# A change to a kernel

A Trainium2 kernel in raw Bass. Each change is traced through the code before it is run; then its result is given, and at the end why.

## The inputs

From the reference program:

~~~python
D_MODEL = 1024
BATCH = 1
SEQ = 256
DEPTH = 2
HEAD_DIM = 64
NSA_HEADS = 8
NSA_GROUPS = 2
NSA_HPG = NSA_HEADS // NSA_GROUPS
CMP_LEN = 32
CMP_STRIDE = 16
CMP_HIDDEN = 256
SEL_BLK = 64
N_SEL = 16
WINDOW = 512
DSA_HEADS = 8
DSA_KV_RANK = 128
IDX_HEADS = 8
IDX_DIM = 64
DSA_TOPK = 256
DIFF_HEADS = 8
DIFF_DIM = 64
D_FF = 4 * D_MODEL
NUM_BUCKETS = 32
MAX_DISTANCE = 128
REL_HEADS = NSA_HEADS + DSA_HEADS
QBLK = 128
N_EVEN = (DEPTH + 1) // 2
N_ODD = DEPTH // 2
ALPHA = (2 * DEPTH) ** 0.25
BETA = (8 * DEPTH) ** -0.25
NEG_INF = -1e30
BIG = 1e9
EPS = 1e-5
NSA_Q = NSA_HEADS * HEAD_DIM
NSA_KV = 2 * NSA_GROUPS * HEAD_DIM
NSA_GATE = NSA_HEADS * 3
DSA_Q = DSA_HEADS * HEAD_DIM
EVEN_SIZES = (NSA_Q, NSA_KV, NSA_KV, NSA_KV, NSA_GATE, DSA_Q, DSA_KV_RANK, IDX_HEADS * IDX_DIM, IDX_DIM, IDX_HEADS)
EVEN_IN = sum(EVEN_SIZES)
EVEN_OUT = NSA_Q + DSA_HEADS * HEAD_DIM
ODD_IN = 3 * DIFF_HEADS * 2 * DIFF_DIM
ODD_OUT = DIFF_HEADS * 2 * DIFF_DIM
DEPTH_2 = 1
CONV_W = 5
def setup_inputs(seed=0):
    out = dict(first_inputs(seed))
    for name, value in second_inputs(seed + 1).items():
        if name != "x":
            out[name + "_2"] = value
    return out
def setup_inputs(seed=0):
    import zlib
    import numpy as np
    out = dict(_drawn_inputs(seed))
    spreads = {}
    factors = {'nsa_pe_k': 19.988,
     'dsa_kv_norm': 8.0,
     'diff_subln': 8.0,
     'dn_out_norm_2': 11.687,
     'q_norm_2': 27.356,
     'k_norm_2': 27.284,
     'norm_mix_post_2': 3.6,
     'norm_mlp_pre_2': 13.642,
     'norm_mlp_post_2': 51.804}
    for name, (base, spread) in spreads.items():
        noise = np.random.default_rng([zlib.crc32(name.encode()), seed]).standard_normal(out[name].shape)
        drawn = base * np.exp(spread * noise) if base else spread * noise
        out[name] = __import__('jax').numpy.asarray(drawn.astype(out[name].dtype))
    for name, factor in factors.items():
        out[name] = (out[name] * factor).astype(out[name].dtype)
    return out
~~~

## The kernel

This version passes the check below. Parts that the changes do not touch are left out, as marked.

~~~python
import math
from contextlib import ExitStack
from functools import partial
import numpy as np
import concourse.bass as bass
from concourse import mybir
F32 = mybir.dt.float32
F32R = mybir.dt.float32r
ALU = mybir.AluOpType
ACT = mybir.ActivationFunctionType
AX_X = mybir.AxisListType.X
ROOTS = "natural_log_exp_and_others"
# ... lines 13 to 57 left out
    at = np.where(dist >= 0, t5_bucket(dist), NUM_BUCKETS)
# ... lines 59 to 113 left out
    def at(self, *name):
        return self.told.get(name, (None, 1)) if self.counting else self.told[name]
# ... lines 116 to 127 left out
    def at(self, name, times=1):
        return self.sems.get(name), 16 * times
# ... lines 130 to 158 left out
        self.at, self.top = 0, 0
# ... lines 160 to 213 left out
        at, n = at_n
        w = w[:, at * n:at * n + n, :]
    return np.ascontiguousarray(w).reshape(P, -1)
def program(nc, I, out):
    ctx = ExitStack()
    with ctx:
        mem = Memory(nc)
        pe, act, vec, pool = (Signal(nc, ctx, n) for n in ("tensor", "scalar", "vector", "gpsimd"))
# ... lines 222 to 320 left out
        after = late_at + (6 + 2 * LEVELS) * P
# ... lines 322 to 1307 left out
        def feature_high(e, by, tag, t, i, dst, halves_, at, rows=P):
# ... lines 1309 to 1311 left out
        def feature_low(e, tag, t, i, dst, halves_, at, rows=P):
# ... lines 1313 to 1691 left out
        mem.at = after_cols
# ... lines 1693 to 1709 left out
        mem.at = two_at
# ... lines 1711 to 1727 left out
        mem.at = phase_base + 4640
# ... lines 1729 to 1735 left out
        o_acc = mem.take("o_acc", QT, 512)
# ... lines 1737 to 1742 left out
        mem.at = after_cols
# ... lines 1744 to 2044 left out
        def by_half(b, rows, n, at=0, groups=4):
# ... lines 2046 to 2052 left out
        before = {(0, 0): (0, 2), (0, 1): (0, 0), (1, 1): (1, 2), (1, 0): (1, 1)}
        def delta_tensor(e, d, t, first):
# ... lines 2055 to 2147 left out
            if real:
                b = ps.take(e, ("o", k), vec, "o_acc", k)
# ... lines 2150 to 2226 left out
        def delta_vector(e, d, t, first):
# ... lines 2228 to 2230 left out
            n_levels = LEVELS if real else 4
            gc, e_tot, e_gc, e_last, bg = (st[:, i, :] for i in range(5))
            beta = ba[0:C, t, 4 * d:4 * d + 4]
            parts, near, far, xs, ws = halves_of(k, B, C, real, back)
            N = HALF if real else C
            level = lambda l, back_, r: wide(half_masks[r, JOIN * back_ + l, 0:N])
            e.wait_ge(*act.at("e_tot_in", k))
            e.tensor_tensor(e_tot[0:C], e_tot[0:C], gc[0:C], ALU.subtract).then_inc(*vec.up("e_tot", k))
            e.wait_ge(*act.at("e_gc", k))
            e.tensor_tensor(bg[0:C], e_gc[0:C], beta, ALU.mult).then_inc(*vec.up("bg", k))
            yield
            Rv = ps.of(("R", k))[:, :].rearrange("p (h c) -> p h c", h=4)
            e.wait_ge(*pe.at("R", k))
            for h in range(4):
                e.scalar_tensor_tensor(B["a"][0:C, h, 0:C], Rv[0:C, h, 0:C], gc[0:C, h:h + 1], masks[0:C, 2 + back, 0:C],
                                       ALU.subtract, ALU.max).then_inc(*vec.up())
                if real:
                    e.scalar_tensor_tensor(B["qk"][0:C, h, 0:C], Rv[0:C, h, 0:C], gc[0:C, h:h + 1], masks[0:C, 4 + back, 0:C],
                                           ALU.subtract, ALU.min).then_inc(*vec.up())
            vec.also("R", k)
            yield
            K = ps.of(("K", k))
            e.wait_ge(*act.at("a", k))
            e.wait_ge(*pe.at("K", k))
            for h in range(4):
                e.scalar_tensor_tensor(B["a"][0:C, h, 0:C], K[0:C, h * P:h * P + C], beta[:, h:h + 1], B["a"][0:C, h, 0:C],
                                       ALU.mult, ALU.mult).then_inc(*vec.up())
            vec.also("a", k)
            yield
            e.wait_ge(*vec.at("a", k))
            for r in parts:
                e.tensor_tensor(xs[r, 0:4, :], B["a"][r, :, r], level(0, 1 - back, r), ALU.mult).then_inc(*vec.up())
            if real:
                e.memset(B["xT"][far, :, near], 0.0).then_inc(*vec.up())
            if k == (0, 2):
                lower_weights(e, OUT2 + 1)
            e.wait_ge(*act.at("aT", k))
            for r in parts:
                e.tensor_tensor(xs[r, 4:8, :], B["aT"][r, :, r], level(0, back, r), ALU.mult).then_inc(*vec.up())
            vec.also("x0", k)
            e.wait_ge(*vec.at("x0", k))
            e.tensor_tensor(xs, half_masks[0:C, 2 * JOIN, 0:N].unsqueeze(1).broadcast_to([C, 8, N]), xs, ALU.subtract).then_inc(
                *vec.up("x", k, 0))
            vec.also("xT", k, 0)
            yield
            for l in range(1, n_levels):
                b = ps.of(("w", k, l))
                e.wait_ge(*pe.at("w", k, l))
                if l == JOIN:
                    e.tensor_copy(ws[far], by_half(b, far, N)).then_inc(*vec.up("w", k, l))
                else:
                    e.tensor_tensor(ws, by_half(b, slice(0, C), N), level(l, 1 - back, slice(0, C)), ALU.mult).then_inc(*vec.up("w", k, l))
                if l == 3 and real:
                    e.tensor_tensor(B["qdec"], B["qdec"], cT[:, 0:4, cols_], ALU.mult).then_inc(*vec.up("qdec", k))
                yield
                b = ps.of(("xT", k, l))
                e.wait_ge(*pe.at("xT", k, l))
                if l == JOIN:
                    e.tensor_scalar(B["xT"][near, :, far], by_half(b, near, N), -1.0, None, ALU.mult).then_inc(*vec.up("xT", k, l))
                elif l == JOIN - 1:
                    e.tensor_tensor(xs[near, 0:4, :], xs[near, 0:4, :], by_half(b, near, N), ALU.subtract).then_inc(*vec.up("x", k, l))
                    for r in parts:
                        e.tensor_tensor(B["xT"][r, :, r], xs[r, 4:8, :], by_half(b, r, N, 4 * HALF), ALU.subtract).then_inc(*vec.up())
                    vec.also("xT", k, l)
                elif l == n_levels - 1:
                    e.tensor_tensor(xs[:, 4:8, :], xs[:, 4:8, :], by_half(b, slice(0, C), N, 4 * HALF), ALU.subtract).then_inc(
                        *vec.up("xT", k, l))
                else:
                    e.tensor_tensor(xs, xs, by_half(b, slice(0, C), N, 0, 8), ALU.subtract).then_inc(*vec.up("x", k, l))
                    vec.also("xT", k, l)
                yield
            if real:
                e.wait_ge(*act.at("qk", k))
                e.wait_ge(*pe.at("qk", k))
                e.tensor_tensor(B["qk"], B["qk"], by_head(ps.of(("qk", k)), P), ALU.mult).then_inc(*vec.up("qk", k))
                yield
            yield
            if real:
                e.wait_ge(*pe.at("o", k))
                b = ps.of(("o", k))[:, :]
# ... lines 2311 to 2316 stand in the diff
            e.wait_ge(*pe.at("s", k))
            if real:
                for h in range(4):
                    e.scalar_tensor_tensor(S[:, h, :], S[:, h, :], e_last[:, h:h + 1], b[:, tok(h)], ALU.mult,
                                           ALU.add).then_inc(*vec.up())
                vec.also("s", k)
# ... lines 2323 to 2329 stand in the diff
                for k, start in [c for c in waiting if c[1] == n]:
                    live.append(chunks(*k, k[1] == 2 or k[0] == k[1]))
                waiting = [c for c in waiting if c[1] > n]
                steps, done, left = (2 if n < 6 or n % 2 else 1), 0, []
                for i, c in enumerate(live):
                    if next(c, "end") != "end":
                        left.append(c)
                    while done * len(live) < steps * (i + 1):
                        next(axial, None)
                        done += 1
                live = left
                n += 1
            for _ in axial:
                pass
        AXIAL = [(pair, t) for pair in range(4) for t in range(QT)]
        def axial_tensor(e):
            for t in range(3):
                r = TT_ROWS[t]
                yield
                yield
                yield
                yield
                if t < 2:
                    if t == 1:
                        keep_running(e, 20, "rot", t)
                    b = ps.take(e, ("aT", t), act, "aT", t)
                    e.wait_ge(*vec.at("rot", t))
                    for i in range(4):
                        m = e.transpose(b[:, tok(i)], rot[:, 2 * i:2 * i + 2, :].rearrange("p a b -> p (a b)"), ident)
                    m.then_inc(*pe.up("aT", t))
                b = ps.take(e, ("akT", t), act, "akT", t)
                e.wait_ge(*vec.at("rot", t))
                e.transpose(b[:, 0:r], rot[0:r, 8:10, :].rearrange("p a b -> p (a b)"), ident[0:r, 0:r]).then_inc(*pe.up("akT", t))
                yield
            for step in range(len(AXIAL) + 2):
                u = step - 2
                if u >= 0:
                    pair, t = AXIAL[u]
                    g = pair // 2
                    if t == 0:
                        ps.take(e, ("heads2", pair), vec, "o", "axial", 4 + pair, hold=True)
                    o = ps.of(("heads2", pair))
                    e.wait_ge(*act.at("paT", u))
                    for kt in range(3):
                        r = TT_ROWS[kt]
                        for i, lo in enumerate(HALVES):
                            m = e.matmul(o[lo, tok(t)], av[0:r, kt, HALVES[g]], paT[u % 2][0:r, i, tok(kt)], start=kt == 0, stop=kt == 2)
                    m.then_inc(*pe.up("avalues", u))
                    if t == 1:
                        pe.also("heads2", pair)
                        ps.give(("heads2", pair))
                    yield
                u = step - 1
                if 0 <= u < len(AXIAL):
                    for i in range(2):
                        z = za[u % 2][:, i, :]
                        b = ps.take(e, ("aturn", u, i), act, "paT", u)
                        e.wait_ge(*act.at("ap", u, i))
                        e.transpose(b[:, 0:P], z[:, 0:P], ident)
                        e.transpose(b[:, P:2 * P], z[:, P:2 * P], ident)
                        e.transpose(b[0:META, 2 * P:3 * P], z[:, SEQ:L2], ident).then_inc(*pe.up("aturn", u, i))
                    yield
                u = step
                if u < len(AXIAL):
                    pair, t = AXIAL[u]
                    for i in range(2):
                        ps.take(e, ("alogits", u, i), act, "ae", u, i)
                    if u == 0:
                        e.wait_ge(*act.at("akT", 2))
                    for i, lo in enumerate(HALVES):
                        e.matmul(ps.of(("alogits", u, i))[:, 0:L2], aT[lo, pair, tok(t)], akT[lo, pair // 2, :],
                                 start=True, stop=True).then_inc(*pe.up("alogits", u, i))
                    yield
        def axial_scalar(e):
            for t in range(3):
                r = TT_ROWS[t]
                h0 = 0 if t < 2 else 8
                e.wait_ge(*(vec.at("rot", t - 1) if t else act.at("aq1")))
                e.activation(sqk[0:r, h0:10, :], aqk[0:r, t, h0:10, :], ACT.Square).then_inc(*act.up("rot_square", t))
                yield
# ... lines 2410 to 2522 left out
        def end_tensor(e):
# ... lines 2524 to 2527 left out
            for t in range(QT):
                b = ps.take(e, ("dn", t), vec, "dn", t)
                e.wait_ge(*vec.at("dn_gated", t))
                for h in range(4):
                    m = e.transpose(b[:, tok(h)], o_acc[:, t, tok(h)], ident)
# ... lines 2533 to 2619 left out
        def end_vector(e):
            for t in range(QT):
                o4 = o_acc[:, t, :].rearrange("p (h c) -> p h c", h=4)
# ... lines 2623 to 2630 left out
                e.tensor_tensor(o_acc[:, t, :], o_acc[:, t, :], z_tok[:, t, :], ALU.mult).then_inc(*vec.up("dn_gated", t))
# ... lines 2632 to 2851 left out
~~~

## The check

Each version is built for the chip and then run in the instruction-level simulator with its race detector on. The run must end, and the outputs must be finite and agree with the reference within bounds. A version can fail by a data race, a semaphore race, a deadlock, NaN or inf, wrong values, a read of memory that it has not written, or a refusal by the build. The simulator fills memory that was never written with NaN and refuses most reads of bytes that still belong to an earlier tile.

## Change 1, to the kernel above

~~~diff
--- before.py
+++ after.py
@@ -2311,6 +2311,7 @@
                 if first:
                     e.tensor_copy(o_acc[:, t, :], b).then_inc(*vec.up("o_acc", k))
                 else:
+                    e.wait_ge(*vec.at("o_acc", (t, t)))
                     e.tensor_tensor(o_acc[:, t, :], o_acc[:, t, :], b, ALU.add).then_inc(*vec.up("o_acc", k))
                     return
             b = ps.of(("s", k))
@@ -2323,7 +2324,7 @@
             else:
                 e.tensor_copy(S, by_head(b, P)).then_inc(*vec.up("s", k))
             yield
-        CHUNKS = (((0, 2), 0), ((1, 2), 0), ((0, 0), 0), ((1, 1), 0), ((0, 1), 4), ((1, 0), 4))
+        CHUNKS = (((0, 2), 0), ((0, 0), 0), ((1, 2), 4), ((1, 1), 4), ((0, 1), 4), ((1, 0), 8))
         def beside_axial(chunks, axial):
             live, waiting, n = [], list(CHUNKS), 0
             while live or waiting:
~~~

### Trace

1. Hunk one adds, in `delta_vector`, a VectorE wait on `vec.at("o_acc", (t, t))` before the add into `o_acc[:, t, :]`. Hunk two rewrites `CHUNKS`: `(0, 0)` moves ahead of `(1, 2)`, the start of `(1, 2)` and `(1, 1)` goes from 0 to 4, `(0, 1)` keeps 4, and `(1, 0)` goes from 4 to 8. No shape or memory offset changes in the printed lines. The issue order of every engine that uses `beside_axial` changes, and with it the order of PSUM takes.

2. Does the new wait name a real event? The producer is `e.tensor_copy(o_acc[:, t, :], b).then_inc(*vec.up("o_acc", k))` with `k` a tuple. `first` is `k[1] == 2 or k[0] == k[1]`, so the copies belong to `(0, 0)` and `(1, 1)`. Chunk `(0, 1)` waits for `("o_acc", (1, 1))` and chunk `(1, 0)` for `("o_acc", (0, 0))`. Both names match.

3. Is that increment issued before the wait on the same VectorE queue? If not, the engine would block for ever. A real chunk in `delta_vector` yields 4 times before the levels. If `LEVELS` is 7, as 128-row chunks suggest, levels 1 to 6 give 12 more, then one after `qk` and one plain yield: 18. The count is the same for first and later chunks whatever `LEVELS` is.
   - `(0, 0)` starts at n=0 and copies at n=18; `(1, 0)` starts at 8 and adds at n=26.
   - `(1, 1)` and `(0, 1)` both start at 4, so copy and add fall in round 22.
   Within a round `for i, c in enumerate(live)` goes by list order. `live.append` keeps `(1, 1)` ahead of `(0, 1)`, and `left` preserves that. The copy is therefore issued first.

4. Does the add read `o_acc[:, 1, :]` too soon after the copy? The two are now one chunk step apart instead of four rounds. After its copy `(1, 1)` issues the four state updates, then `(0, 1)` waits for `pe.at("o", k)`. The Trainium skill says that the VectorE drain does not make a same-engine read-after-write safe and that a semaphore is required. The new `e.wait_ge(*vec.at("o_acc", (t, t)))` stands directly before the add and closes it.

5. State recurrence: `before` makes `(0, 0)` follow `(0, 2)`, `(0, 1)` follow `(0, 0)`, `(1, 1)` follow `(1, 2)` and `(1, 0)` follow `(1, 1)`. The new starts are 0/0, 0/4, 4/4 and 4/8, the same distances as before: 0, 4, 0, 4. In each zero-distance pair the meta chunk comes first in `live`, and it has only four levels (3 loop trips, 6 yields), so it reaches `s` near its 11th yield against 18. No predecessor falls behind its successor.

6. Start filter: could a chunk never start? At n=0, `waiting` keeps starts 4, 4, 4, 8; at n=4 three enter; at n=8 the last enters. The `while live or waiting` loop has live chunks throughout, and n would rise in any case. All six start.

7. Can the PSUM order lock up? At n=0 to 3 two chunks are live where four were; from n=4 five; from n=8 six, since `(0, 2)` lasts to about n=12. The old peak was six from n=4. Axial work per round depends only on `steps`: at n=0 with two live, `done * 2 < 2 * (i + 1)` gives one axial step after each chunk, two in all. The take of `("o", k)` names `vec, "o_acc", k`. In round 22 its new wait depends only on the earlier copy, whose `pe` `o` event comes from the chunk visited earlier in the round. No cycle appears. The bank chooser itself is left out.

8. Buffers: the selection of `B`, `S` and `st` is left out, so sharing between chunks cannot be checked there. Visible waits such as `act.at("e_gc", k)` and `pe.at("R", k)` are keyed by the chunk. `if k == (0, 2): lower_weights(...)` still sits in the first chunk at the same round.

9. Tail: `end_vector` rewrites `o_acc` after both adds in program order. The last two updates are still `(0, 1)` at n=22, then `(1, 0)` at n=26, so the relative order of the final writers is kept; the opening waits there are left out.

10. Weighing: the arithmetic is unchanged and every printed dependency keeps its order. The riskiest new access is the add of `(0, 1)` into `o_acc[:, 1, :]` just behind the copy of `(1, 1)`, closed by the added wait. What remains open is a hidden buffer or bank rotation tied to the old order. The forecast is that the version passes.

Verdict before the run: it passes the check (chance of passing: 77 in 100).

### Result

The version passed the check. It also gave the right result on a Trainium2 chip.

## Why change 1 passed

A near version failed with a data race:

~~~text
RaceCondition: Single-core race (core 0)
READ(o_acc_204) without proper synchronization with prior op WRITE(o_acc_204) which is DVE instruction #1165, but this READ is only synchronized with DVE instructions through #1160.
Prior Instruction I-12401 : DVE TensorCopy wait:S[tensor_delta]>=145 out=[dt.float32@o_acc_204_set+512:[[1024, 128], [1, 512]]] in=[dt.float32@bank6_set:[[512, 128], [1, 512]]]  update:S[vector_delta]++1
[cut]
~~~

From that version to this one:

~~~diff
--- before.py
+++ after.py
@@ -2312,4 +2312,5 @@
                     e.tensor_copy(o_acc[:, t, :], b).then_inc(*vec.up("o_acc", k))
                 else:
+                    e.wait_ge(*vec.at("o_acc", (t, t)))
                     e.tensor_tensor(o_acc[:, t, :], o_acc[:, t, :], b, ALU.add).then_inc(*vec.up("o_acc", k))
                     return
~~~

The reordering could most easily have broken at `o_acc[:, 1, :]`. Under the new `CHUNKS`, `(1, 1)` and `(0, 1)` both start at 4. The copy of `(1, 1)` and the add of `(0, 1)` therefore fall in the same round, with four state updates of `(1, 1)` between them in the printed code.

The near version differs only by lacking `e.wait_ge(*vec.at("o_acc", (t, t)))`. Its message names `DVE TensorCopy` writing `o_acc_204_set+512` as #1165, while the read is synchronized only through #1160. Offset 512 fits t = 1, so the writer is the copy of `(1, 1)`. The message as printed does not name the reader, but the one line that removes the race stands directly before the add, and the add for t = 1 is that of `(0, 1)`.

The deciding rule is in the Trainium skill: VectorE's DRAIN does not make a same-engine read-after-write safe, and a semaphore removes the hazard. The skill also says that one intervening VectorE operation removed the stale read it measured on trn2, but the race detector still reported the near version, with four updates in between. The added wait sits directly before the add and names exactly that copy's increment, already issued on the same queue.

In the kernel before the change, `(1, 1)` started at 0 and `(0, 1)` at 4, so four rounds separated the two. Later cross-engine waits likely covered the copy there; the deciding `delta_tensor` lines are left out. The near version was not run on a chip in what is shown.

The trace in hindsight. Step 4 decided it: it found the one-step distance in round 22 and closed it with the added wait, and step 3 rightly ruled out a self-wait. Recounted: 4 yields, 12 for an assumed `LEVELS` of 7, then 2, make 18; so copy and add meet at n=22, and the other pair at 18 and 26. The live peaks of five and six and the start distances 0, 4, 0, 4 also hold. No step's conclusion is false here, though step 4 says that the skill requires a semaphore without the skill's remark that one intervening VectorE operation also removed the measured stale read.

Step 3 assumed `LEVELS`. Step 7 lacked the bank chooser, step 8 the choice of `B`, `S` and `st`, and step 9 the opening waits of `end_vector`. The pass settles those doubts for this order of chunks.

To carry over. When a change to start rounds brings two VectorE accesses of one accumulator closer together, check that a wait that covers the earlier write, directly or through another engine's waits, or an explicit drain stands before the later read. Queue order and the distance of the old schedule do not supply it.
